# PSUM bank plan for the modulation rows and columns, the last modulation chunks, and an earlier gate broadcast

A Trainium2 kernel in raw Bass, reviewed for correctness before it was run.

## The reference

~~~python
import jax, jax.numpy as jnp
from jax import lax
import numpy as np
D_MODEL = 1024
BATCH = 1
SEQ = 256
DEPTH = 2
CTX_LEN = 256
GRID_W = 64
GLA_HEADS = 4
GLA_DK = 64
GLA_DV = 128
GLA_KW = GLA_HEADS * GLA_DK
GLA_VW = GLA_HEADS * GLA_DV
DECAY_RANK = 16
GATE_NORMALIZER = 16.0
CHUNK = 64
CONV_CH = D_MODEL - GLA_VW
CONV_K = 3
MIX_W = GLA_VW + CONV_CH
PROJ_SIZES = (GLA_KW, GLA_KW, GLA_VW, GLA_VW, DECAY_RANK, DECAY_RANK, CONV_CH, CONV_CH, CONV_CH)
PROJ_W = sum(PROJ_SIZES)
D_FF = 2816
N_EXPERTS = 8
TOP_K = 2
D_FF_EXPERT = 3584
N_DENSE = (DEPTH + 1) // 2
N_MOE = DEPTH // 2
EPS = 1e-6
kernel_name = "hybrid_gla_shortconv_moe_dit"
def rmsnorm(x, g):
    xf = x.astype(jnp.float32)
    y = xf * lax.rsqrt(jnp.mean(xf * xf, axis=-1, keepdims=True) + EPS)
    return (y * g.astype(jnp.float32)).astype(x.dtype)
def modulate(x, shift, scale):
    return x * (1 + scale) + shift
def split_proj(p):
    idx = [int(v) for v in np.cumsum(PROJ_SIZES)[:-1]]
    return jnp.split(p, idx, axis=-1)
def to_heads(t, dh):
    b, l, w = t.shape
    return t.reshape(b, l, w // dh, dh).transpose(0, 2, 1, 3)
def gla_chunk_scan(q, k, v, log_a, s0):
    b_, h_, l_, dk = q.shape
    dv = v.shape[-1]
    nc = l_ // CHUNK
    def to_chunks(t):
        return t.reshape(b_, h_, nc, CHUNK, t.shape[-1]).transpose(2, 0, 1, 3, 4)
    tril = jnp.tril(jnp.ones((CHUNK, CHUNK), dtype=bool))
    def step(s, inp):
        qc, kc, vc, gc = [t.astype(jnp.float32) for t in inp]
        bcum = jnp.cumsum(gc, axis=-2)
        o_inter = jnp.einsum('bhcd,bhde->bhce', qc * jnp.exp(bcum), s)
        diff = bcum[:, :, :, None, :] - bcum[:, :, None, :, :]
        decay = jnp.exp(jnp.where(tril[:, :, None], diff, -jnp.inf))
        attn = jnp.einsum('bhid,bhijd->bhij', qc, decay * kc[:, :, None, :, :])
        o_intra = jnp.einsum('bhij,bhje->bhie', attn, vc)
        b_last = bcum[:, :, -1, :]
        s_new = jnp.exp(b_last)[..., None] * s + jnp.einsum(
            'bhjd,bhje->bhde', kc * jnp.exp(b_last[:, :, None, :] - bcum), vc)
        return s_new, o_inter + o_intra
    s_fin, o = lax.scan(step, s0, (to_chunks(q), to_chunks(k), to_chunks(v), to_chunks(log_a)))
    o = o.transpose(1, 2, 0, 3, 4).reshape(b_, h_, l_, dv)
    return o.astype(q.dtype), s_fin
def gla_bidir(q, k, v, la_f, la_b, s0_f, s0_b):
    o_f, s_f = gla_chunk_scan(q, k, v, la_f, s0_f)
    flip = lambda t: jnp.flip(t, axis=2)
    o_b, s_b = gla_chunk_scan(flip(q), flip(k), flip(v), flip(la_b), s0_b)
    return o_f + flip(o_b), s_f, s_b
def gla_inputs(parts, w_dec, b_dec):
    q, k, v, _, a_f, a_b = parts[:6]
    qh = to_heads(q * (GLA_DK ** -0.5), GLA_DK)
    kh = to_heads(k, GLA_DK)
    vh = to_heads(v, GLA_DV)
    la_f = to_heads(jax.nn.log_sigmoid(a_f @ w_dec[0] + b_dec[0]) / GATE_NORMALIZER, GLA_DK)
    la_b = to_heads(jax.nn.log_sigmoid(a_b @ w_dec[1] + b_dec[1]) / GATE_NORMALIZER, GLA_DK)
    return qh, kh, vh, la_f, la_b
def gla_output(o, g, gain):
    b_, h_, l_, dv = o.shape
    on = rmsnorm(o, gain).transpose(0, 2, 1, 3).reshape(b_, l_, h_ * dv)
    return on * jax.nn.silu(g)
def short_conv(gate_b, gate_c, h, w, n_seg, seg_len):
    b_, l_, ch = h.shape
    u = (gate_c * h).reshape(b_ * n_seg, seg_len, ch)
    y = lax.conv_general_dilated(u, w[:, None, :].astype(u.dtype), window_strides=(1,), padding='SAME',
                                 dimension_numbers=('NWC', 'WIO', 'NWC'), feature_group_count=ch)
    return gate_b * y.reshape(b_, l_, ch)
def swiglu(h, w1, w3, w2):
    return (jax.nn.silu(h @ w1) * (h @ w3)) @ w2
def moe_swiglu(h, w_r, w1e, w3e, w2e):
    logits = (h @ w_r).astype(jnp.float32)
    vals, idx = lax.top_k(logits, TOP_K)
    wts = jax.nn.softmax(vals, axis=-1)
    comb = jnp.sum(jax.nn.one_hot(idx, N_EXPERTS, dtype=jnp.float32) * wts[..., None], axis=-2).astype(h.dtype)
    out = jnp.zeros_like(h)
    for e in range(N_EXPERTS):
        out = out + comb[..., e:e + 1] * swiglu(h, w1e[e], w3e[e], w2e[e])
    return out
def setup_inputs(seed: int = 0) -> dict:
    key = jax.random.key(seed)
    ks = iter(jax.random.split(key, 32))
    nrm = lambda shape, scale: jax.random.normal(next(ks), shape, jnp.float32) * scale
    gain = lambda shape: 1.0 + nrm(shape, 0.02)
    d = D_MODEL
    return {
        "x": nrm((BATCH, SEQ, d), 1.0),
        "c": nrm((BATCH, d), 1.0),
        "ctx": nrm((BATCH, CTX_LEN, d), 1.0),
        "c_ctx": nrm((d,), 1.0),
        "w_mod": nrm((DEPTH, d, 6 * d), d ** -0.5),
        "b_mod": nrm((DEPTH, 6 * d), 0.02),
        "g_mix_pre": gain((DEPTH, d)),
        "g_mix_post": gain((DEPTH, d)),
        "w_in": nrm((DEPTH, d, PROJ_W), d ** -0.5),
        "w_decay": nrm((DEPTH, 2, DECAY_RANK, GLA_KW), DECAY_RANK ** -0.5),
        "b_decay": nrm((DEPTH, 2, GLA_KW), 0.5),
        "gla_norm": gain((DEPTH, GLA_DV)),
        "conv_w": nrm((DEPTH, CONV_K, CONV_CH), CONV_K ** -0.5),
        "w_out": nrm((DEPTH, MIX_W, d), MIX_W ** -0.5),
        "g_ffn_pre": gain((DEPTH, d)),
        "g_ffn_post": gain((DEPTH, d)),
        "w1": nrm((N_DENSE, d, D_FF), d ** -0.5),
        "w3": nrm((N_DENSE, d, D_FF), d ** -0.5),
        "w2": nrm((N_DENSE, D_FF, d), D_FF ** -0.5),
        "w_router": nrm((N_MOE, d, N_EXPERTS), d ** -0.5),
        "e_w1": nrm((N_MOE, N_EXPERTS, d, D_FF_EXPERT), d ** -0.5),
        "e_w3": nrm((N_MOE, N_EXPERTS, d, D_FF_EXPERT), d ** -0.5),
        "e_w2": nrm((N_MOE, N_EXPERTS, D_FF_EXPERT, d), D_FF_EXPERT ** -0.5),
    }
def reference(x, c, ctx, c_ctx, w_mod, b_mod, g_mix_pre, g_mix_post, w_in, w_decay, b_decay, gla_norm,
              conv_w, w_out, g_ffn_pre, g_ffn_post, w1, w3, w2, w_router, e_w1, e_w3, e_w2):
    b_, l_, _ = x.shape
    rows = l_ // GRID_W
    ctx_len = ctx.shape[1]
    silu_c = jax.nn.silu(c)
    silu_cc = jax.nn.silu(c_ctx)
    xc = ctx
    for i in range(DEPTH):
        last = i == DEPTH - 1
        sh1, sc1, gt1, sh2, sc2, gt2 = jnp.split((silu_c @ w_mod[i] + b_mod[i])[:, None, :], 6, axis=-1)
        csh1, csc1, cgt1, csh2, csc2, cgt2 = jnp.split(silu_cc @ w_mod[i] + b_mod[i], 6, axis=-1)
        p = split_proj(modulate(rmsnorm(x, g_mix_pre[i]), sh1, sc1) @ w_in[i])
        pc = split_proj(modulate(rmsnorm(xc, g_mix_pre[i]), csh1, csc1) @ w_in[i])
        s_zero = jnp.zeros((ctx.shape[0], GLA_HEADS, GLA_DK, GLA_DV), jnp.float32)
        o_c, s_f, s_b = gla_bidir(*gla_inputs(pc, w_decay[i], b_decay[i]), s_zero, s_zero)
        o_x, _, _ = gla_bidir(*gla_inputs(p, w_decay[i], b_decay[i]), s_f, s_b)
        y_x = jnp.concatenate([
            gla_output(o_x, p[3], gla_norm[i]),
            short_conv(p[6], p[7], p[8], conv_w[i], rows, GRID_W),
        ], axis=-1) @ w_out[i]
        x = x + gt1 * rmsnorm(y_x, g_mix_post[i])
        if not last:
            y_c = jnp.concatenate([
                gla_output(o_c, pc[3], gla_norm[i]),
                short_conv(pc[6], pc[7], pc[8], conv_w[i], 1, ctx_len),
            ], axis=-1) @ w_out[i]
            xc = xc + cgt1 * rmsnorm(y_c, g_mix_post[i])
        j = i // 2
        if i % 2 == 0:
            ffn = lambda h: swiglu(h, w1[j], w3[j], w2[j])
        else:
            ffn = lambda h: moe_swiglu(h, w_router[j], e_w1[j], e_w3[j], e_w2[j])
        x = x + gt2 * rmsnorm(ffn(modulate(rmsnorm(x, g_ffn_pre[i]), sh2, sc2)), g_ffn_post[i])
        if not last:
            xc = xc + cgt2 * rmsnorm(ffn(modulate(rmsnorm(xc, g_ffn_pre[i]), csh2, csc2)), g_ffn_post[i])
    return x
_drawn_inputs = setup_inputs
def setup_inputs(seed=0):
    import zlib
    import numpy as np
    out = dict(_drawn_inputs(seed))
    spreads = {}
    factors = {'gla_norm': 4.047}
    for name, (base, spread) in spreads.items():
        noise = np.random.default_rng([zlib.crc32(name.encode()), seed]).standard_normal(out[name].shape)
        drawn = base * np.exp(spread * noise) if base else spread * noise
        out[name] = __import__('jax').numpy.asarray(drawn.astype(out[name].dtype))
    for name, factor in factors.items():
        out[name] = (out[name] * factor).astype(out[name].dtype)
    return out
~~~

## The kernel before

This version passed the check below.

Parts that the change does not touch are left out, as marked.

~~~python
from contextlib import ExitStack
from itertools import islice
import numpy as np
import concourse.bass as bass
from concourse import mybir
F32 = mybir.dt.float32
BF16 = mybir.dt.bfloat16
F32R = mybir.dt.float32r
I32 = mybir.dt.int32
U8 = mybir.dt.uint8
ALU = mybir.AluOpType
ACT = mybir.ActivationFunctionType
LOG_AND_EXP = "natural_log_exp_and_others"
AX_X = mybir.AxisListType.X
P = 128
D = 1024
KD = D // P
CTX, SEQ = 256, 256
TOK = CTX + SEQ
TT = SEQ // P
DEPTH = 2
HEADS, DK, DV = 4, 64, 128
RT = HEADS * DK // P
RANK = 16
CHUNK = 64
NCH = TOK // CHUNK
NG = TOK // P
GATE_NORM = 16.0
EPS = 1e-6
DFF = 2816
JF = DFF // P
NE = 8
DFE = 3584
JE = DFE // P
LEVELS = [32, 16, 8, 4, 2, 1]
COL = {"qk": 0, "v": 512, "g": 1024, "a": 1536, "B": 1568, "C": 2080, "h": 2592}
BM, GMP, GMO, GFP, GFO, BD, GN, CW, CC, CX = 0, 48, 56, 64, 72, 80, 84, 85, 97, 105
VROWS = 113
MODS = {"start": ((0, 0), (0, 1), (0, 2), (0, 3)), "keys": ((0, 4), (0, 5)), "added": ((0, 6), (0, 7)),
# ... lines 40 to 42 left out
LATE = {"added": "keys", "states": "added", "outputs": "states", "residual": "outputs", "entry": "residual",
        "second": "entry", "entry1": "second", "keys1": "entry1", "states1": "keys1"}
def turned_at(place):
    chunks = MODS[place]
    if place in LATE.values():
# ... lines 48 to 51 left out
SLOTS = 4
CHUNKW = KD * 512
IN_AT = SLOTS * CHUNKW
HIGH_AT = IN_AT + KD * TOK
ROWS_AT = HIGH_AT + 3 * KD * P
RINGW = ROWS_AT + 1024
UNITS = 2 * JF
PAIRS = KD // 2
IN_UNITS = []
# ... lines 61 to 64 left out
PAIR_UNITS = [unit for unit in IN_UNITS if unit[0] in ("qk", "v") and unit[2] < PAIRS - 1]
IN_AT_UNIT = {unit: u for u, unit in enumerate(IN_UNITS)}
BLK = 512
NB = DFE // BLK
PIECES = 6
PIECE = 4 * BLK
ESLOTS = RINGW // PIECE + 2
WORK = 15360
FEW = 64
SPANS = [[b for b in (2 * s, 2 * s + 1) if b < NB] for s in range((NB + 1) // 2)]
NS = len(SPANS)
ROUNDS = [2 * KD // (4 // len(blocks)) for blocks in SPANS]
# ... lines 77 to 80 left out
ORDER = sum([gate_up(s) + (downs(s - 1) if s else []) for s in range(NS)], []) + downs(NS - 1)
PLACE = {piece: n for n, piece in enumerate(ORDER)}
PER = len(ORDER)
HIGHS = 3
STEPS = 2 * NB
SUMS = [(t, half) for half in range(2) for t in range(2)]
NEAR_SUMS, FAR_SUMS = (2, 3, 6, 7), (0, 1, 6, 7)
# ... lines 88 to 171 left out
def plan():
# ... lines 173 to 176 left out
    def rot():
        turn[0] += 1
        return (turn[0] - 1) % 4
    def mods(place, banks=None):
        at = [0]
        def nxt():
# ... lines 183 to 195 left out
    for n, ch in enumerate(start):
# ... lines 197 to 199 left out
        if n == 2:
            use(("ssq", 0), 4)
    use(("mcol", *start[-1]), rot())
    for L in range(DEPTH):
        blocks = range(4) if L == 0 else range(2, 4)
        if L:
            use(("ssq", 2 * L), 4)
            mods("entry1", (6, 7))
        for m in range(RT):
            use(("q", L, m), rot(), ("qk", L))
# ... lines 210 to 217 left out
            use(("v", L, g), rot(), ("v", L))
        for b in blocks:
            use(("P", L, 0, b), 4 + b)
        for s in range(len(LEVELS)):
            if s < 2:
                use(("g", L, 2 * s), rot(), ("g", L))
                use(("g", L, 2 * s + 1), rot(), ("g", L))
            else:
                for w in "ChB":
                    use((w, L, s - 2), rot(), (w, L))
            for b in blocks:
                use(("P", L, s + 1, b), 4 + b)
        mods("keys1" if L else "keys", (turn[0] % 4, (turn[0] + 1) % 4))
        for i in range(4):
            use(("kt", L, i), 4 + i)
        if L == 0:
            mods("added")
        for i in range(4):
            use(("U", L, 0, i), rot())
        for i in range(4):
            use(("U", L, 1, i), 4 + i)
        if L == 0:
            mods("states")
        else:
            mods("states1", (5, 4))
        for h in range(HEADS):
            use(("o", L, h), rot())
        for h in range(HEADS):
            use(("oss", L, h), 4 + h)
        if L == 0:
            mods("outputs", (4, 5, 6, 7))
        for m in range(KD):
            use(("y", L, m), rot(), ("wo", L, m // 4))
        use(("yss", 2 * L), 4)
        if L == 0:
            mods("residual", (6, 7, 0, 1, 2, 3))
        else:
            first, second = MODS["last"]
            use(("mrow", *first), 6, ("mod", *first))
            use(("mrow", *second), 7, ("mod", *second))
            use(("mcol", *first), 6)
        use(("ssq", 2 * L + 1), 5)
        if L:
            use(("mcol", *second), 7)
        if L == 0:
            mods("entry", (6, 7))
            for j in range(JF):
                use(("ffg", j), rot(), ("ff", j // 2))
                use(("ffu", j), rot(), ("ff", j // 2))
            for half in range(2):
                for m in range(4):
                    use(("y2", 4 * half + m), 4 + m if half == 0 else rot(), *[("w2", half, i) for i in range(3)])
            use(("yss", 1), 4)
            mods("second", (5, 6, 7))
    use(("lg",), 6)
    for i in range(4):
        use(("ht", i), rot())
    use(("pos",), 7)
    for i in range(2):
        use(("gate", i), i)
    for i in range(4):
        use(("out", i), (0, 1, 4, 5)[i])
    return uses
def hybrid_backbone(nc, x, c, ctx_in, c_ctx, w_mod, b_mod, g_mix_pre, g_mix_post, w_in, w_decay, b_decay, gla_norm,
                    conv_w, w_out, g_ffn_pre, g_ffn_post, w1, w3, w2, w_router, e_w1, e_w3, e_w2, out):
    uses = plan()
    tile_at, bank_of, nth_of = {}, {}, {}
    chunk_order, chunk_last = [], {}
    count = [0] * 8
    for n, (name, bank, chunks) in enumerate(uses):
        tile_at[name], bank_of[name], nth_of[name] = n, bank, count[bank]
        count[bank] += 1
        for ch in chunks:
# ... lines 291 to 294 left out
    chunk_order.remove(("qk", 1))
    chunk_order.insert(chunk_order.index(("mod", *MODS["second"][0])), ("qk", 1))
    chunk_order.insert(chunk_order.index(("mod", *MODS["residual"][0])), ("ff", 0))
    for half in range(2):
        for i in range(2):
# ... lines 300 to 309 left out
    with ExitStack() as stack:
        def sb(name, shape, dt=F32):
            return stack.enter_context(nc.sbuf_tensor(name, shape, dt))
        def sem(name):
            return stack.enter_context(nc.semaphore(name))
        def sb_twice(name, shape):
            with nc.sbuf_tensor(name + "_rounded", shape, F32R) as rounded:
# ... lines 317 to 322 left out
        with nc.sbuf_tensor("below_rounded", [P, JF * TOK], F32):
            with nc.sbuf_tensor("work_rounded", [P, WORK - JF * TOK], F32R) as work_r:
# ... lines 325 to 345 left out
        ps = [stack.enter_context(nc.psum_tensor(f"ps{i}", [P, 512], F32)) for i in range(8)]
# ... lines 347 to 526 left out
        def wait_drained(eng, name):
            eng.wait_ge(drained[bank_of[name]], nth_of[name] + 1)
        def drains(ins, name):
            ins.then_inc(drained[bank_of[name]], 1)
        def bank(name):
            return ps[bank_of[name]]
# ... lines 533 to 618 left out
        def _(sp):
# ... lines 620 to 649 left out
            for e in range(NE):
# ... lines 651 to 654 left out
                for key in ORDER:
# ... lines 656 to 658 left out
                    elif turn_ == 0:
                        wait_tile(sp, ("mcol", 1, 11) if s == ESLOTS - 3 else ("y", 1, KD - 1))
                    else:
                        wait_free(sp, e * PER + PLACE[key] - ESLOTS)
# ... lines 663 to 692 left out
        def _(pe):
            at = [0]
            def begin(name, ahead=0):
                assert tile_at[name] == at[0] + ahead, name
                if nth_of[name]:
                    pe.wait_ge(drained[bank_of[name]], nth_of[name])
                return bank(name)
            def end(ins):
                ins.then_inc(tile_ready, 1)
                at[0] += 1
# ... lines 703 to 709 left out
            def add_square(name, k, tiles, n):
                if k == 0 and nth_of[name]:
                    pe.wait_ge(drained[bank_of[name]], nth_of[name])
                pe.wait_ge(sq_ready, nsq[0] + 1)
                ins = pe.matmul(bank(name)[:, 0:n], ones[:], sq[:, nsq[0] % 2, 0:n],
# ... lines 715 to 728 left out
            def added_squares(name, added, n):
                pe.wait_ge(drained[bank_of[name]], nth_of[name])
                pe.wait_ge(sq_used, squares_used[name] + added)
                pe.matmul(bank(name)[:, 0:n], ones[:], tmp[:, 0, 0:n], start=True, stop=False)
# ... lines 733 to 735 left out
            def square_sum(name, tiles, n):
                for k in range(tiles):
                    add_square(name, k, tiles, n)
            def mod_rows(layer, i):
                acc = begin(("mrow", layer, i))
                w = weights(("mod", layer, i))
# ... lines 742 to 746 left out
                end(ins)
            def mod_cols(layer, i):
                acc = begin(("mcol", layer, i))
                wait_drained(pe, ("mrow", layer, i))
                for m in range(4):
                    ins = pe.transpose(acc[:, m * P:(m + 1) * P], mrow[:, m * P:(m + 1) * P], ident[:])
                end(ins)
            def mods(place):
                turns = iter(turned_at(place))
                for n, ch in enumerate(MODS[place]):
# ... lines 757 to 765 left out
            def project_in(name, unit, c0):
# ... lines 767 to 771 left out
                end(ins)
            def product(acc, w_high_, w_low_, x_high_, x_low_, first, last):
                pe.matmul(acc, w_high_, x_high_, start=first, stop=False)
                pe.matmul(acc, w_high_, x_low_, start=False, stop=False)
                return pe.matmul(acc, w_low_, x_high_, start=False, stop=last)
            def row_products(n, tiles, x_high_, x_low_, first, last):
                pe.wait_ge(high_row, n + 1)
                for acc, c0, w_high_, w_low_ in tiles:
# ... lines 780 to 809 left out
            for L in range(DEPTH):
# ... lines 811 to 914 left out
                for pairs in ((0,), (1,)) if L == 0 else ((0, 1),):
# ... lines 916 to 922 left out
                    for d in range(2):
# ... lines 924 to 927 left out
                        for r in pairs:
                            for ch in range(2 * groups[0], NCH):
# ... lines 930 to 933 left out
                                for p in range(2):
                                    rows_ = slice(DK * p, DK * p + DK)
                                    last.append(pe.matmul(accs[2 * r + p][:, o - c0:o - c0 + CHUNK],
                                                          states[rows_, d, ch, r, :], lvl[rows_, 1, d, r, o:o + CHUNK],
                                                          start=False, stop=(d == 1), skip_group_check=True))
                            if d == 1:
                                end(last[0])
                                end(last[1])
                for h in range(HEADS):
                    square_sum(("oss", L, h), 1, n)
                if L == 0:
                    mods("outputs")
                order = (4, 5, 6, 7, 0, 1, 2, 3)
                def y_products(acc, m, part_):
                    high, low = in_unit(("y", L, m))
                    for i in part_:
                        k = order[i]
                        pe.wait_ge(mix_split, KD * L + i + 1)
                        ins = product(acc[:, 0:n], high[:, k, :], low[:, k, :], in_high[:, k, c0:], x_high[:, k, c0:],
                                      i == 0, i == KD - 1)
                    return ins
                accs = []
                for m in range(3):
                    accs.append(begin(("y", L, m), m))
                    y_products(accs[m], m, range(0, 4))
                for m in range(3):
                    end(y_products(accs[m], m, range(4, KD)))
                for m in range(3, KD):
                    end(y_products(begin(("y", L, m)), m, range(KD)))
                last_square(("yss", 2 * L), n)
                if L == 0:
                    mods("residual")
                else:
                    first, second = MODS["last"]
                    mod_rows(*first)
                    mod_rows(*second)
                    mod_cols(*first)
                square_sum(("ssq", 2 * L + 1), KD, n)
                if L:
                    mod_cols(*second)
                if L == 0:
                    mods("entry")
                    first = range(3)
                    accs = [begin(unit_tile(u), u) for u in first]
                    pe.wait_ge(w_split, len(first))
                    for k in range(KD):
                        tiles = [(accs[u][:], 0, w_high[:, u, k, :], unit_weights(u, ring_r)[:, k, :]) for u in first]
                        row_products(KD + k, tiles, x_high[:, k, :], x_low[:, k, :], k == 0, k == KD - 1)
                    for u in range(len(first), UNITS):
                        acc = begin(unit_tile(u))
                        pe.wait_ge(w_split, u + 1)
                        high, low = unit_high(u), unit_weights(u, ring_r)
                        for k in range(KD):
                            ins = product(acc[:], high[:, k, :], low[:, k, :], x_high[:, k, :], x_low[:, k, :],
                                          k == 0, k == KD - 1)
                        end(ins)
                    for half in range(2):
                        accs = []
                        for m in range(4):
                            name = ("y2", 4 * half + m)
                            pe.wait_ge(drained[bank_of[name]], nth_of[name])
                            accs.append(bank(name))
                        for i in range(3):
                            w = slot(("w2", half, i), ring_r).rearrange("p (k n) -> p k n", k=KD)
                            for k in range(8 * i, min(8 * i + 8, JF)):
                                d = half * JF + k
                                pe.wait_ge(w2_split, 2 * d + 2)
                                for m in range(4):
                                    cols = slice(m * P, (m + 1) * P)
                                    ins = product(accs[m][:], w2_high[d % 4][:, cols], w[:, k - 8 * i, cols],
                                                  ff_high[d % 4], ff_low[d % 4],
                                                  k == 0, k == JF - 1)
                                    if k == JF - 1:
                                        end(ins)
                                if k < JF - 1:
                                    ins.then_inc(w2_used, 1)
                    added_squares(("yss", 1), 4, TOK)
                    mods("second")
            acc = begin(("lg",))
            for k in range(KD):
                pe.wait_ge(h_ready, 3 * KD + k + 1)
                for t in range(TT):
                    ins = pe.matmul(acc[:, t * NE:(t + 1) * NE], hT[:, k, CTX + t * P:CTX + (t + 1) * P], wr[:, k, :],
                                    start=(k == 0 and t == 0), stop=(k == KD - 1), skip_group_check=True)
            end(ins)
            for i in range(4):
                acc = begin(("ht", i))
                for j in range(4):
                    k = 4 * (i % 2) + j
                    o = CTX + (i // 2) * P
                    ins = pe.transpose(acc[:, j * P:(j + 1) * P], hT[:, k, o:o + P], ident[:])
                end(ins)
            pe.wait_ge(sel_counted, 1)
            pe.wait_ge(consts2_done, 3)
            sel = small[:, 0:2, :]
            acc = begin(("pos",))
            pe.matmul(acc[:, 0:NE], before, sel[:, 0, :], start=True, stop=True)
            pe.matmul(acc[:, NE:2 * NE], ones[:], sel[:, 0, :], start=True, stop=False)
            pe.matmul(acc[:, NE:2 * NE], before, sel[:, 1, :], start=False, stop=True)
            pe.matmul(acc[:, 2 * NE:3 * NE], ones[:], sel[:, 0, :], start=True, stop=False)
            end(pe.matmul(acc[:, 2 * NE:3 * NE], ones[:], sel[:, 1, :], start=False, stop=True))
            for b in range(8):
                pe.wait_ge(drained[b], max(nth_of[n] for n in tile_at if bank_of[n] == b and tile_at[n] < at[0]) + 1)
            pe.wait_ge(gate_diag_ready, 1)
            for i in range(2):
                acc = begin(("gate", i))
                for j in range(4):
                    ins = pe.matmul(acc[:, j * P:(j + 1) * P], ones[:], gate_diag[:, 4 * i + j, :], start=True,
                                    stop=True)
                end(ins)
            pe.wait_ge(route_ready, 1)
            def gather(e, half):
                acc = ps[4 + half]
                for j in range(4):
                    m = 4 * half + j
                    for t in range(TT):
                        ins = pe.matmul(acc[:, j * P:(j + 1) * P], htok[:, t, m * P:(m + 1) * P],
                                        selg[:, e % 2, t, 0:P], start=(t == 0), stop=(t == TT - 1))
                ins.then_inc(gather_ready, 1)
            def turn_weights(e):
                for t in range(TT):
                    ins = pe.transpose(ps[7][:, t * P:(t + 1) * P], selw[:, e % 2, t, 0:P], ident[:])
# ... lines 1056 to 1075 left out
            def few_hidden(e, s, part_):
                H = FEW
# ... lines 1078 to 1103 left out
            def few(e):
                H = FEW
                pe.sem_inc(extra_ready, 3)
                pe.sem_inc(high_used, PER)
                def turn(b):
                    pe.wait_ge(hid_ready, e * STEPS + 2 * b + 2)
                    if b >= 2:
# ... lines 1111 to 1151 left out
            def few_end(e):
                H = FEW
# ... lines 1154 to 1156 left out
            def mid(e):
                if e:
                    narrow_next = pe.mark_branch_hint_location()
                pe.sem_inc(extra_ready, 3)
                def piece_product(key, outs, high, low, first, last, parts=(range(4),)):
                    n = e * PER + PLACE[key]
                    w_high_ = highs[n % HIGHS]
# ... lines 1164 to 1182 left out
                def hidden(s, part_):
# ... lines 1184 to 1187 left out
                    for i in range(part_ * half, (part_ + 1) * half):
# ... lines 1189 to 1197 left out
                        if i >= ROUNDS[s] - 2:
                            ins.then_inc(gu_ready if i % 2 else egate_ready, 2 * nb)
                def turn(b):
                    pe.wait_ge(hid_ready, e * STEPS + 2 * b + 2)
                    if b >= 2:
# ... lines 1203 to 1248 left out
            def big(e):
# ... lines 1250 to 1267 left out
                def down(s):
                    for b in SPANS[s]:
                        for t in range(2):
# ... lines 1271 to 1285 left out
                            ins.then_inc(y_ready, 1)
                def turn(s):
                    for t in range(2):
                        for b in SPANS[s]:
# ... lines 1290 to 1295 left out
                for s in range(NS):
# ... lines 1297 to 1315 left out
                    if s:
                        down(s - 1)
                    turn(s)
                down(NS - 1)
                next_gather(e)
                if e + 1 < NE:
                    turn_weights(e + 1)
                pe.wait_ge(y_vector, STEPS * (e + 1))
                add_slots(e, lambda s, half: (yslot2 if s else yslot)[:, half * 512:(half + 1) * 512],
                          lambda s, half: swt2[:, :] if s else swt[:, e % 2, :], 2)
                last_gather(e)
            pe.wait_ge(sel_ready, 4)
            gather(0, 0)
            turn_weights(0)
            gather(0, 1)
            for i in range(2):
                pe.wait_ge(drained[bank_of["gate", i]], nth_of["gate", i] + 1)
            outs_at = at[0]
            def rest():
                at[0] = outs_at
                for i in range(4):
                    acc = begin(("out", i))
                    for j in range(4):
                        k = 4 * (i % 2) + j
                        o = CTX + (i // 2) * P
                        ins = pe.transpose(acc[:, j * P:(j + 1) * P], xT[:, k, o:o + P], ident[:])
                    end(ins)
            lay_out(nc, pe, "pe", count_of, few_head, few, few_end, mid, mid_end, big, rest)
        @block.scalar
        def _(act):
# ... lines 1346 to 1403 left out
            def output_high(m):
# ... lines 1405 to 1407 left out
                wait_used(act, u - 3)
                act.copy(in_high_words(u), in_words(u)).then_inc(y1_high, 1)
            def gated(name, m, layer, s, c0):
                gate = modv[:, layer, s, m]
# ... lines 1412 to 1423 left out
            act.preload_act_table_set(LOG_AND_EXP)
            def take_rows(*chunks):
                for layer, i in chunks:
                    wait_tile(act, ("mrow", layer, i))
                    if (layer, i) != (0, 0):
                        wait_tile(act, ("mcol", *mod_order[mod_order.index((layer, i)) - 1]))
                    drains(act.copy(mrow, bank(("mrow", layer, i))[:]), ("mrow", layer, i))
            start_squares = iter(range(KD))
# ... lines 1432 to 1442 left out
            for L in range(DEPTH):
# ... lines 1444 to 1511 left out
                if L == 0:
                    take_rows(*MODS["added"])
                    take_rows(*MODS["states"])
                for m in range(HEADS):
                    wait_drained(act, ("g", L, m))
                    act.activation(mixT[:, m, c0:], mixT[:, m, c0:], ACT.Silu).then_inc(gate_ready, 1)
                act.preload_act_table_set(LOG_AND_EXP)
                if L:
                    for m in range(3):
                        output_high(m)
                    take_rows(*MODS["states1"])
                for h in range(HEADS):
                    wait_tile(act, ("o", L, h))
                    square(bank(("o", L, h))[:, 0:n], n)
                outputs = MODS["outputs"] if L == 0 else ()
                for h in range(HEADS):
                    if h == HEADS - 1:
                        take_rows(*outputs[0:1])
                    inverse_rms(("oss", L, h), n, DV)
                take_rows(*outputs[1:])
                wait_mods(L, 2)
                for m in range(KD):
                    wait_tile(act, ("y", L, m))
                    square(bank(("y", L, m))[:, 0:n], n)
                    if L and m + 3 < KD:
                        output_high(m + 3)
                    if m < KD - 1:
                        gated(("y", L, m), m, L, 2, c0)
                inverse_rms(("yss", 2 * L), n, D)
                gated(("y", L, KD - 1), KD - 1, L, 2, c0)
                take_rows(*(MODS["residual"] if L == 0 else MODS["last"][0:1]))
                for k in range(KD):
                    act.wait_ge(res_ready, 2 * L * KD + k + 1)
                    square(xT[:, k, c0:], n)
                if L:
                    take_rows(*MODS["last"][1:2])
                inverse_rms(("ssq", 2 * L + 1), n, D)
                if L == 0:
                    take_rows(*MODS["entry"])
                modulate(2 * L + 1, L, 3, c0, x_high if L == 0 else None)
                if L == 0:
                    for j in range(JF):
                        wait_tile(act, ("ffg", j))
                        if j >= 2:
                            wait_drained(act, ("ffu", j - 2))
                        drains(act.activation(tmp[:, j % 2, :], bank(("ffg", j))[:], ACT.Silu), ("ffg", j))
                    act.preload_act_table_set(LOG_AND_EXP)
                    for m in range(KD):
                        wait_tile(act, ("y2", m))
                        square(bank(("y2", m))[:], n)
                        if m < 4:
                            gated(("y2", m), m, 0, 5, 0)
                    inverse_rms(("yss", 1), n, D)
                    for m in range(4, KD):
                        gated(("y2", m), m, 0, 5, 0)
                    take_rows(*MODS["second"])
            act.wait_ge(logits_in, 2)
            act.activation(small[:, 4:6, :], small[:, 2:4, :], ACT.Exp).then_inc(ex_ready, 1)
            for i in range(4):
                wait_tile(act, ("ht", i))
                drains(act.copy(htok[:, i // 2, (i % 2) * 512:(i % 2 + 1) * 512], bank(("ht", i))[:]), ("ht", i))
            for i in range(2):
                wait_tile(act, ("gate", i))
                drains(act.copy(gate_rows[:, 4 * i:4 * i + 4, :],
                                bank(("gate", i))[:].rearrange("p (k n) -> p k n", k=4)), ("gate", i))
            act.wait_ge(route_ready, 1)
            def take_gather(e, to):
                act.wait_ge(gather_ready, 2 * e + 2)
                act.copy(to[:, 4:8, :], ps[5][:].rearrange("p (m t) -> p m t", m=4)).then_inc(xsel_scalar, 1)
            def few(e):
                H = FEW
                act.sem_inc(high_ready, PER)
                take_gather(e, xsel)
                for blocks in SPANS:
                    for b in blocks:
                        act.wait_ge(gu_ready, e * STEPS + 2 * b + 2)
                        if b >= 2:
# ... lines 1589 to 1592 left out
                    for b in blocks:
                        act.wait_ge(turn_ready, e * STEPS + 2 * b + 2)
                        act.copy(eh[:, b % 2, 0:256], ps[6 + b % 2][:, 0:256]).then_inc(eh_ready, 2)
            def few_end(e):
                act.wait_ge(y_ready, STEPS * (e + 1))
                act.copy(yslot[0:FEW, 0:512], ps[0][0:FEW, :]).then_inc(y_scalar, STEPS)
            def mid(e):
                narrow_next = act.mark_branch_hint_location()
                def split(n):
                    if n < PER:
                        at_ = e * PER + n
                        wait_piece(act, e, ORDER[n])
                        if at_ >= HIGHS:
                            act.wait_ge(high_used, at_ - HIGHS + 1)
                            act.wait_ge(low_ready, at_ - HIGHS + 1)
                        act.copy(highs[at_ % HIGHS], piece_words(e, ORDER[n])).then_inc(high_ready, 1)
                def gate(b):
                    act.wait_ge(egate_ready, e * STEPS + 2 * b + 2)
                    if b >= 2:
# ... lines 1612 to 1615 left out
                def turned(b):
                    act.wait_ge(turn_ready, e * STEPS + 2 * b + 2)
                    act.copy(eh_high[:, b % 2, :], ps[6 + b % 2][:]).then_inc(eh_ready, 2)
                for n in range(PER + 2):
                    if n == 2:
# ... lines 1621 to 1629 left out
                act.wait_ge(y_ready, STEPS * e + STEPS // 2)
                act.copy(yslot[:, 0:512], ps[0][:]).then_inc(y_scalar, STEPS)
                return narrow_next
            def big(e):
                act.sem_inc(high_ready, PER)
                take_gather(e, xsel)
                for blocks in SPANS:
# ... lines 1637 to 1642 left out
                    for t in range(2):
                        for b in blocks:
                            act.wait_ge(turn_ready, e * STEPS + big_step(b, t) + 1)
                            act.copy(big_eh[:, 2 * t + b % 2, :], ps[6 + b % 2][:]).then_inc(eh_ready, 1)
                act.sem_inc(y_scalar, STEPS)
                if e == NE - 1:
# ... lines 1649 to 1662 left out
        def _(dve):
# ... lines 1664 to 1746 left out
            def split_mix(k, c0):
                step(high_part(in_high[:, k, c0:], mixT[:, k, c0:]))
                wait_step()
                low_part(x_high[:, k, c0:], mixT[:, k, c0:], in_high[:, k, c0:].bitcast(F32)).then_inc(mix_split, 1)
            def low_row(norm, k, low, high):
                dve.wait_ge(h_ready, KD * norm + k + 1)
# ... lines 1753 to 1755 left out
            def inverse(n):
                n_rs[0] += 1
                dve.wait_ge(rs_ready, n_rs[0])
                return rs[:, (n_rs[0] - 1) % 2, 0:n]
            def normalise(norm, c0, split=None, between=()):
                r = inverse(TOK - c0)
                for k in range(KD):
# ... lines 1763 to 1791 left out
            def add_squares(name, n, between):
                for k in range(KD - 1):
                    add_one_square(name, k, n)
                    between(k)
            def take_mods(*chunks):
                for layer, i in chunks:
                    name = ("mcol", layer, i)
# ... lines 1799 to 1831 left out
            for L in range(DEPTH):
# ... lines 1833 to 1949 left out
                for d in range(2):
                    order = list(range(NCH)) if d == 0 else list(range(3, -1, -1)) + list(range(NCH - 1, 3, -1))
                    seen = set()
                    for at_, ch in enumerate(order):
# ... lines 1954 to 1979 left out
                        wait_step()
                    dve.tensor_copy(small[:, 14, 3 + d:4 + d], ones[:, 0:1]).then_inc(states_ready, 1)
                if L:
                    output_low(0, 1)
# ... lines 1984 to 2010 left out
                if L == 0:
                    take_mods(*turned_at("outputs"))
                def units_between(k):
                    if k + 3 < KD:
                        if L:
                            output_low(k + 3)
                        else:
                            split_in(("y", L, k + 3))
                    if L == 0 and k == KD - 3:
                        for u in range(3):
                            split_unit(u)
                add_squares(("yss", 2 * L), n, units_between)
                add_branch(2 * L, lambda k: ("y", L, k), c0)
                take_mods(*(turned_at("residual") if L == 0 else MODS["last"][0:1]))
                normalise(2 * L + 1, c0, None if L else (x_low, x_high))
                if L:
                    take_mods(*MODS["last"][1:2])
                    dve.wait_ge(mod_ready, 12 * DEPTH)
                    for k in range(KD):
                        ins = dve.tensor_scalar(gate_diag[:, k, :], ident[:], modv[:, 1, 5, k, 1:2], None, ALU.mult)
                    ins.then_inc(gate_diag_ready, 1)
                if L == 0:
                    take_mods(*turned_at("entry"))
                    for j in range(JF):
                        for u in (2 * j + 3, 2 * j + 4):
                            if u < UNITS:
                                split_unit(u)
                        if j == JF - 1:
                            split_step(0)
                            split_step(1)
                        wait_tile(dve, ("ffu", j))
                        wait_drained(dve, ("ffg", j))
                        drains(dve.tensor_tensor(ffh[:, j, :], tmp[:, j % 2, :], bank(("ffu", j))[:], ALU.mult),
                               ("ffu", j))
                    for d in range(2, 2 * JF):
# ... lines 2046 to 2050 left out
                    add_branch(1, lambda k: ("y2", k), 0)
                    take_mods(*turned_at("second"))
            dve.wait_ge(iota2_done, 3)
            dve.tensor_copy(slotno, iota_s).then_inc(consts2_done, 1)
# ... lines 2055 to 2058 left out
            lg = small[:, 12:14, :]
            drains(dve.tensor_copy(lg, bank(("lg",))[:, 0:TT * NE].rearrange("p (t e) -> p t e", t=TT)), ("lg",))
            wait_drained(dve, ("lg",))
            top = small[:, 11, 0:TT]
# ... lines 2063 to 2104 left out
            wait_drained(dve, ("pos",))
            dve.tensor_copy(small[:, 14, 2:3], ones[:, 0:1]).then_inc(route_ready, 1)
            def select(e):
                if e >= 2:
# ... lines 2109 to 2116 left out
            def arrange():
                R = NE - 1
# ... lines 2119 to 2171 left out
            def few(e):
                H = FEW
# ... lines 2174 to 2192 left out
            def few_end(e):
                H = FEW
# ... lines 2195 to 2197 left out
            def mid(e):
                narrow_next = dve.mark_branch_hint_location()
                dve.sem_inc(extra_done, 3)
                def split(n):
                    if n < PER:
                        at_ = e * PER + n
                        dve.wait_ge(high_ready, at_ + 1)
                        low_part(piece_words(e, ORDER[n], ring_r), piece_words(e, ORDER[n]),
                                 highs[at_ % HIGHS].bitcast(F32)).then_inc(low_ready, 1)
                def gate(b):
                    dve.wait_ge(esg_ready, e * STEPS + 2 * b + 2)
                    dve.wait_ge(gu_ready, e * STEPS + 2 * b + 2)
# ... lines 2210 to 2286 left out
            def rest():
                def gate_row(i):
                    cols = slice((i % 2) * 512, (i % 2 + 1) * 512)
                    dve.wait_ge(sum_done, 4 * (NE - 1) + SUMS.index((i // 2, i % 2)) + 1)
                    dve.tensor_tensor(osb[:, i // 2, cols].rearrange("p (k n) -> p k n", k=4),
                                      yacc[:, i // 2, cols].rearrange("p (k n) -> p k n", k=4),
                                      gate_rows[:, 4 * (i % 2):4 * (i % 2) + 4, :], ALU.mult).then_inc(y_gated, 1)
                gate_row(0)
                gate_row(1)
# ... lines 2296 to 2309 left out
_INS = ["x", "c", "ctx", "c_ctx", "w_mod", "b_mod", "g_mix_pre", "g_mix_post", "w_in", "w_decay", "b_decay",
        "gla_norm", "conv_w", "w_out", "g_ffn_pre", "g_ffn_post", "w1", "w3", "w2", "w_router",
        "e_w1", "e_w3", "e_w2"]
def kernel(**inputs):
# ... lines 2314 to 2317 left out
    for name in _INS:
        a = np.ascontiguousarray(inputs[name])
        arrays[f"in_{name}"] = a
        args.append(nc.dram_tensor(f"in_{name}", a.shape, mybir.dt.from_np(a.dtype), kind="ExternalInput").ap())
    args.append(nc.dram_tensor("out_0", (1, SEQ, D), F32, kind="ExternalOutput").ap())
# ... lines 2323 to 2326 left out
~~~

## The change

The edit removes stalls of the tensor engine around the modulation tiles and the final gate. The "keys1" and "outputs" places get bank lists whose last column tile no longer needs a bank that the vector engine drains late. The two last chunks go through the common `mods` helper on banks 6 and 7. The gate diagonal is built before the last normalisation, and its two broadcast tiles move ahead of the logits onto banks 4 and 7, so that they leave the router's critical path.

~~~diff
--- before.py
+++ after.py
@@ -226,9 +226,10 @@
                 for w in "ChB":
                     use((w, L, s - 2), rot(), (w, L))
             for b in blocks:
                 use(("P", L, s + 1, b), 4 + b)
-        mods("keys1" if L else "keys", (turn[0] % 4, (turn[0] + 1) % 4))
+        a, b = turn[0] % 4, (turn[0] + 1) % 4
+        mods("keys1" if L else "keys", (a, b, a, a) if L else (a, b))
         for i in range(4):
             use(("kt", L, i), 4 + i)
         if L == 0:
             mods("added")
@@ -244,22 +245,17 @@
             use(("o", L, h), rot())
         for h in range(HEADS):
             use(("oss", L, h), 4 + h)
         if L == 0:
-            mods("outputs", (4, 5, 6, 7))
+            mods("outputs", (4, 5, 6, 7, 4, 6))
         for m in range(KD):
             use(("y", L, m), rot(), ("wo", L, m // 4))
         use(("yss", 2 * L), 4)
         if L == 0:
             mods("residual", (6, 7, 0, 1, 2, 3))
         else:
-            first, second = MODS["last"]
-            use(("mrow", *first), 6, ("mod", *first))
-            use(("mrow", *second), 7, ("mod", *second))
-            use(("mcol", *first), 6)
+            mods("last", (6, 7))
         use(("ssq", 2 * L + 1), 5)
-        if L:
-            use(("mcol", *second), 7)
         if L == 0:
             mods("entry", (6, 7))
             for j in range(JF):
                 use(("ffg", j), rot(), ("ff", j // 2))
@@ -268,14 +264,14 @@
                 for m in range(4):
                     use(("y2", 4 * half + m), 4 + m if half == 0 else rot(), *[("w2", half, i) for i in range(3)])
             use(("yss", 1), 4)
             mods("second", (5, 6, 7))
+    for i in range(2):
+        use(("gate", i), (4, 7)[i])
     use(("lg",), 6)
     for i in range(4):
         use(("ht", i), rot())
     use(("pos",), 7)
-    for i in range(2):
-        use(("gate", i), i)
     for i in range(4):
         use(("out", i), (0, 1, 4, 5)[i])
     return uses
 def hybrid_backbone(nc, x, c, ctx_in, c_ctx, w_mod, b_mod, g_mix_pre, g_mix_post, w_in, w_decay, b_decay, gla_norm,
@@ -960,18 +956,10 @@
                     end(y_products(accs[m], m, range(4, KD)))
                 for m in range(3, KD):
                     end(y_products(begin(("y", L, m)), m, range(KD)))
                 last_square(("yss", 2 * L), n)
-                if L == 0:
-                    mods("residual")
-                else:
-                    first, second = MODS["last"]
-                    mod_rows(*first)
-                    mod_rows(*second)
-                    mod_cols(*first)
+                mods("residual" if L == 0 else "last")
                 square_sum(("ssq", 2 * L + 1), KD, n)
-                if L:
-                    mod_cols(*second)
                 if L == 0:
                     mods("entry")
                     first = range(3)
                     accs = [begin(unit_tile(u), u) for u in first]
@@ -1008,8 +996,15 @@
                                 if k < JF - 1:
                                     ins.then_inc(w2_used, 1)
                     added_squares(("yss", 1), 4, TOK)
                     mods("second")
+            pe.wait_ge(gate_diag_ready, 1)
+            for i in range(2):
+                acc = begin(("gate", i))
+                for j in range(4):
+                    ins = pe.matmul(acc[:, j * P:(j + 1) * P], ones[:], gate_diag[:, 4 * i + j, :], start=True,
+                                    stop=True)
+                end(ins)
             acc = begin(("lg",))
             for k in range(KD):
                 pe.wait_ge(h_ready, 3 * KD + k + 1)
                 for t in range(TT):
@@ -1033,15 +1028,8 @@
             pe.matmul(acc[:, 2 * NE:3 * NE], ones[:], sel[:, 0, :], start=True, stop=False)
             end(pe.matmul(acc[:, 2 * NE:3 * NE], ones[:], sel[:, 1, :], start=False, stop=True))
             for b in range(8):
                 pe.wait_ge(drained[b], max(nth_of[n] for n in tile_at if bank_of[n] == b and tile_at[n] < at[0]) + 1)
-            pe.wait_ge(gate_diag_ready, 1)
-            for i in range(2):
-                acc = begin(("gate", i))
-                for j in range(4):
-                    ins = pe.matmul(acc[:, j * P:(j + 1) * P], ones[:], gate_diag[:, 4 * i + j, :], start=True,
-                                    stop=True)
-                end(ins)
             pe.wait_ge(route_ready, 1)
             def gather(e, half):
                 acc = ps[4 + half]
                 for j in range(4):
@@ -1327,10 +1315,8 @@
             pe.wait_ge(sel_ready, 4)
             gather(0, 0)
             turn_weights(0)
             gather(0, 1)
-            for i in range(2):
-                pe.wait_ge(drained[bank_of["gate", i]], nth_of["gate", i] + 1)
             outs_at = at[0]
             def rest():
                 at[0] = outs_at
                 for i in range(4):
@@ -1538,14 +1524,12 @@
                     if m < KD - 1:
                         gated(("y", L, m), m, L, 2, c0)
                 inverse_rms(("yss", 2 * L), n, D)
                 gated(("y", L, KD - 1), KD - 1, L, 2, c0)
-                take_rows(*(MODS["residual"] if L == 0 else MODS["last"][0:1]))
+                take_rows(*MODS["residual" if L == 0 else "last"])
                 for k in range(KD):
                     act.wait_ge(res_ready, 2 * L * KD + k + 1)
                     square(xT[:, k, c0:], n)
-                if L:
-                    take_rows(*MODS["last"][1:2])
                 inverse_rms(("ssq", 2 * L + 1), n, D)
                 if L == 0:
                     take_rows(*MODS["entry"])
                 modulate(2 * L + 1, L, 3, c0, x_high if L == 0 else None)
@@ -1564,17 +1548,17 @@
                     inverse_rms(("yss", 1), n, D)
                     for m in range(4, KD):
                         gated(("y2", m), m, 0, 5, 0)
                     take_rows(*MODS["second"])
+            for i in range(2):
+                wait_tile(act, ("gate", i))
+                drains(act.copy(gate_rows[:, 4 * i:4 * i + 4, :],
+                                bank(("gate", i))[:].rearrange("p (k n) -> p k n", k=4)), ("gate", i))
             act.wait_ge(logits_in, 2)
             act.activation(small[:, 4:6, :], small[:, 2:4, :], ACT.Exp).then_inc(ex_ready, 1)
             for i in range(4):
                 wait_tile(act, ("ht", i))
                 drains(act.copy(htok[:, i // 2, (i % 2) * 512:(i % 2 + 1) * 512], bank(("ht", i))[:]), ("ht", i))
-            for i in range(2):
-                wait_tile(act, ("gate", i))
-                drains(act.copy(gate_rows[:, 4 * i:4 * i + 4, :],
-                                bank(("gate", i))[:].rearrange("p (k n) -> p k n", k=4)), ("gate", i))
             act.wait_ge(route_ready, 1)
             def take_gather(e, to):
                 act.wait_ge(gather_ready, 2 * e + 2)
                 act.copy(to[:, 4:8, :], ps[5][:].rearrange("p (m t) -> p m t", m=4)).then_inc(xsel_scalar, 1)
@@ -2020,16 +2004,15 @@
                         for u in range(3):
                             split_unit(u)
                 add_squares(("yss", 2 * L), n, units_between)
                 add_branch(2 * L, lambda k: ("y", L, k), c0)
-                take_mods(*(turned_at("residual") if L == 0 else MODS["last"][0:1]))
-                normalise(2 * L + 1, c0, None if L else (x_low, x_high))
+                take_mods(*turned_at("residual" if L == 0 else "last"))
                 if L:
-                    take_mods(*MODS["last"][1:2])
                     dve.wait_ge(mod_ready, 12 * DEPTH)
                     for k in range(KD):
                         ins = dve.tensor_scalar(gate_diag[:, k, :], ident[:], modv[:, 1, 5, k, 1:2], None, ALU.mult)
                     ins.then_inc(gate_diag_ready, 1)
+                normalise(2 * L + 1, c0, None if L else (x_low, x_high))
                 if L == 0:
                     take_mods(*turned_at("entry"))
                     for j in range(JF):
                         for u in (2 * j + 3, 2 * j + 4):
~~~

## The check

The check is the build for the chip, then a run in the instruction-level simulator with its race detector on. The run must end, and the outputs must be finite and agree with the reference within bounds. The ways it can end:

A. it passes
B. a data race: two accesses to the same memory (SBUF, PSUM or DRAM) that nothing orders, a PSUM bank conflict among them
C. a semaphore race: a wait that different increments can meet, or an increment or clear that is not ordered with a wait and can change what the wait sees
D. deadlock or hang: instructions wait on each other for ever, whether the build finds the cycle, the simulator stops, or the run times out
E. NaN or inf turns up in an output or on the way
F. wrong values: finite, but they differ from the reference by more than the check allows
G. a read of memory that was never written or still holds another tile's data, or an access out of bounds
H. the build refuses the kernel: no space, an operand or instruction that the hardware rules do not allow, or a check of the builder such as low-precision accumulation
I. the chip stops the program with an error

## The review, before the run

Some helper bodies are hidden, so the tile order inside `mods` is inferred.

**Handshake.** `begin` makes PE wait until every earlier tile of the bank is drained: `pe.wait_ge(drained[bank_of[name]], nth_of[name])`. Row tiles are drained by ACT in `take_rows`, column tiles by DVE in `take_mods`. `take_rows` copies into the single SBUF buffer `mrow`. Before that copy it waits for the previous chunk's transposes: `wait_tile(act, ("mcol", *mod_order[mod_order.index((layer, i)) - 1]))`. That wait would be redundant unless row n is issued before column n-1. The start block and the old "last" code have the same shape. So a place in `LATE` runs row0, column of the previous place, row1, column0, and so on.

A rule follows: column n-1 must not share a bank with row n directly before it. PE would wait for row n to be drained, while ACT would wait for column n-1 before draining it.

**"outputs", `(4, 5, 6, 7, 4, 6)`.** Six entries fit three chunks. Row0 is on 4, the held-over column on 5, row1 on 6, column0 on 7, row2 on 4 and column1 on 6. Column1 reuses row1's bank, which it must see drained anyway, and row2 is on another bank. Safe, and PE no longer waits for DVE to drain bank 5.

**"keys1", `(a, b, a, a)`.** This deserves the least trust. Four entries fit two chunks; "keys1" is both a key and a value of `LATE`, so it has two rows and two columns.
- row0 goes to a.
- The held-over column goes to b.
- row1 goes to a, after row0 is drained.
- column0 goes to a, directly after row1.

Take bank a's count as c when row0 begins. Row0's drain makes it c+1 and lets row1 start. Column0 has `nth_of` c+2, so PE needs row1's drain. ACT reaches row1 in `take_rows`, passes `wait_tile(mrow1)`, then waits for column0's `tile_ready`. PE cannot issue column0, so neither moves. The old `(a, b)` cycled to a, b, a, b. Column0 then waited only for DVE to drain the held-over column, which ends. If the held-over column came first, the last pair would still be row1 and column0 on a. Only a one-chunk "keys1" would escape, and then the added entries would do nothing.

**"last", `(6, 7)`.** It is not in `LATE` or its values, so all its columns should turn here: rows on 6 and 7, column (first) on 6, column (second) on 7. ACT drains the second row after the first column is ready. No cycle, and plan and PE keep one order, so the assert in `begin` should hold.

**Gate tiles.** Bank 4 last held `yss` and bank 7 the last column; both are drained before the gates start. PE waits for `gate_diag_ready`. DVE signals it after `take_mods` and before `normalise`, needing only columns PE has already issued. ACT drains both gates before `logits_in`; `pos` on bank 7 waits for the gate through `begin`. No cycle.

**Removed gate waits.** The loop `for b in range(8): pe.wait_ge(drained[b], ...)` now follows the gate tiles, so it covers banks 4 and 7 before `gather` writes `ps[4]`. Safe. `out` on banks 0, 1, 4, 5 takes its recomputed `nth_of`.

**SBUF.** `gate_diag` and `gate_rows` are written earlier. Their placement is hidden, so an overlap with live data is possible, but it would lie after "keys1" in the run.

**Semaphores.** ACT and DVE both increment one `drained[b]`, but PE's wait between tiles orders those increments. The gate matmuls keep their operands, `start` and `stop` flags, so PSUM accumulation is unchanged. Numerics do not change.

Chances: A 0.16, B 0.06, C 0.02, D 0.70, E 0.01, F 0.02, G 0.01, H 0.02, I 0.00.

Forecast: D

## The result

The version deadlocked.

~~~text
DeadlockException: Deadlock detected!
simulate(): machine quiescent with 22 timeline(s) still parked — deadlock:
  core 0 I-1668: parked on SemWait { wait: SyncWait { sync_type: semaphore, id: 103, ant_name: Some("bank2_drained"), wait_mode: sem_ge_imm, wait_value: Some(43), wait_reg: None }, receive_overhead_ns: 35 }
  core 0 I-1669: parked on DeviceAcquire { device: Engine { engine: Pool, component: WAIT_STAGE }, role: OTHER, parts: DeviceParts { mask: 65535, mode: 0 } }
  core 0 I-1670: parked on DeviceAcquire { device: Engine { engine: Pool, component: WAIT_STAGE }, role: OTHER, parts: DeviceParts { mask: 65535, mode: 0 } }
  core 0 I-1671: parked on DeviceAcquire { device: Engine { engine: Pool, component: WAIT_STAGE }, role: OTHER, parts: DeviceParts { mask: 65535, mode: 0 } }
  core 0 I-180: parked on SemWait { wait: SyncWait { sync_type: semaphore, id: 100, ant_name: Some("tile_ready"), wait_mode: sem_ge_imm, wait_value: Some(249), wait_reg: None }, receive_overhead_ns: 0 }
  core 0 I-20435: parked on SemWait { wait: SyncWait { sync_type: semaphore, id: 100, ant_name: Some("tile_ready"), wait_mode: sem_ge_imm, wait_value: Some(236), wait_reg: None }, receive_overhead_ns: 8 }
  core 0 I-20437: parked on DeviceAcquire { device: Engine { engine: Activation, component: WAIT_STAGE }, role: OTHER, parts: DeviceParts { mask: 65535, mode: 0 } }
  core 0 I-20439: parked on DeviceAcquire { device: Engine { engine: Activation, component: WAIT_STAGE }, role: OTHER, parts: DeviceParts { mask: 65535, mode: 0 } }
  core 0 I-20441: parked on DeviceAcquire { device: Engine { engine: Activation, component: WAIT_STAGE }, role: OTHER, parts: DeviceParts { mask: 65535, mode: 0 } }
  core 0 I-20443: parked on DeviceAcquire { device: Engine { engine: Activation, component: WAIT_STAGE }, role: OTHER, parts: DeviceParts { mask: 65535, mode: 0 } }
  core 0 I-20445: parked on DeviceAcquire { device: Engine { engine: Activation, component: WAIT_STAGE }, role: OTHER, parts: DeviceParts { mask: 65535, mode: 0 } }
  core 0 I-20447: parked on DeviceAcquire { device: Engine { engine: Activation, component: WAIT_STAGE }, role: OTHER, parts: DeviceParts { mask: 65535, mode: 0 } }
  core 0 I-20449: parked on DeviceAcquire { device: Engine { engine: Activation, component: WAIT_STAGE }, role: OTHER, parts: DeviceParts { mask: 65535, mode: 0 } }
  core 0 I-20451: parked on DeviceAcquire { device: Engine { engine: Activation, component: WAIT_STAGE }, role: OTHER, parts: DeviceParts { mask: 65535, mode: 0 } }
[cut]
~~~

## The repair

A later version passed the same check. Against the failing version:

~~~diff
--- before.py
+++ after.py
@@ -221,20 +221,19 @@
         for s in range(len(LEVELS)):
             if s < 2:
                 use(("g", L, 2 * s), rot(), ("g", L))
                 use(("g", L, 2 * s + 1), rot(), ("g", L))
             else:
                 for w in "ChB":
                     use((w, L, s - 2), rot(), (w, L))
             for b in blocks:
                 use(("P", L, s + 1, b), 4 + b)
-        a, b = turn[0] % 4, (turn[0] + 1) % 4
-        mods("keys1" if L else "keys", (a, b, a, a) if L else (a, b))
+        mods("keys1" if L else "keys", (turn[0] % 4, (turn[0] + 1) % 4))
         for i in range(4):
             use(("kt", L, i), 4 + i)
         if L == 0:
             mods("added")
         for i in range(4):
             use(("U", L, 0, i), rot())
         for i in range(4):
             use(("U", L, 1, i), 4 + i)
         if L == 0:
~~~

## Why

**The fault.** The bank list for layer 1's "keys1" place puts two tiles that must be live together into one bank:

`mods("keys1" if L else "keys", (a, b, a, a) if L else (a, b))`

The body of `mods` is left out. The order used here is inferred from `LATE`, from `take_rows` and from the message: row0, the column held over from "entry1", row1, column0. The list places row0 on a, the held-over column on b, and row1 and column0 both on a.

**Code order on ACT.** For row1, `take_rows` does three things in turn. It waits for row1's tile. It then waits for column0's tile: `wait_tile(act, ("mcol", *mod_order[mod_order.index((layer, i)) - 1]))`. Only then does it copy row1 into `mrow` and drain the bank. The second wait is needed, because `mrow` still holds row0, which column0's transposes read.

**Code order on PE.** PE finishes row1, then enters `begin` for column0: `pe.wait_ge(drained[bank_of[name]], nth_of[name])`. Only afterwards does it issue the transposes and raise `tile_ready`.

Let c be bank a's drain count when row0 begins.
- Row0's drain makes it c+1, which admits row1.
- Column0 needs c+2, which is row1's drain.
- ACT gives that drain only after column0's tile, and column0's tile comes only after the drain.

PE and ACT therefore wait on each other for ever.

**The message.** I-20435 waits for `tile_ready` 236. It is most likely ACT's, since the Activation instructions after it queue for that engine's wait stage. If `wait_tile` asks for index plus one, it wants tile index 235.

Another instruction, I-180, waits for 249, index 248. The difference is 13, so 12 tiles lie between. In layer 1 the plan puts exactly 12 between the last "keys1" tile and the first "states1" tile: four `kt` and eight `U`. Index 235 is then column0 and index 248 is the first row of "states1". That fits a loader on the sync engine that has passed row1's chunk and waits for the next one to be released. The owner of I-180 is an inference.

**The repair.** It restores `(turn[0] % 4, (turn[0] + 1) % 4)`. If the list cycles, the tiles go a, b, a, b. Column0's bank wait is then for DVE to drain the held-over column, which precedes it and does not depend on row1. Row1 stays in its bank while column0 turns row0, ACT drains it afterwards, and the cycle is gone. This is a cure: the circular dependency is removed and no check is weakened.

The repair's one hunk changes nothing else. The six-entry "outputs" list, the "last" place on `(6, 7)`, the earlier gate tiles and the moved `gate_diag` all stay in the version that passed. None of them had to change for the kernel to pass. Layer 0 used `(a, b)` in both versions.

**Not settled.** The message is cut, and no line for PE's own wait is shown, so neither bank a's number nor its count can be read off. I-1668, which waits for `bank2_drained` 43 ahead of queued Pool instructions, cannot be tied to a tile from the printed lines. It may simply be work further down that was starved. The single-hunk repair decides the cause; the exact tile order rests on inference.

## On a chip

The chip would hang too, because both waits are ordinary semaphore waits in the kernel's code and neither can ever be met. The Trainium skill's page "Debugging Trainium Hangs" lists an unsatisfiable set of semaphore waits among the causes of kernel hangs; an execute that outlives its time limit is reported as `NRT_TIMEOUT` or as status 1204. No chip run is shown.

## The review in hindsight

The review was right in both letter and cause. The deciding step was to turn one ACT wait into a bank rule before looking at the lists: "column n-1 must not share a bank with row n directly before it." It then laid `(a, b, a, a)` over the inferred tile order and counted: "Column0 has `nth_of` c+2, so PE needs row1's drain." The values 236 and 249 in the message agree with that tile order. The review also tested another possible position of the held-over column and found the same last pair on bank a, so the forecast did not hang on where the hidden body of `mods` puts that column. It still rested on a "keys1" of two chunks and on row n being issued before column n-1. The parts it cleared ("outputs", "last", the gate tiles) stayed in the version that passed.

## What to carry to other kernels

When PSUM banks are reassigned, list the tiles in issue order and write beside each one which engine drains it and what that engine waits for first. A tile must not be given the bank of an earlier tile whose drain waits for the new tile. Here a single staging buffer (`mrow`) made row n's drain depend on column n-1, so those two tiles needed different banks. When a bank list is changed to avoid a slow drain, check that the drain now waited for can happen before the tile that waits for it.
